# A change to a kernel

A Trainium2 kernel in raw Bass. Each change is traced through the code before it is run; then its result is given, and at the end why.

## The inputs

From the reference program:

~~~python
D_MODEL = 1024
BATCH = 1
SEQ = 1024
DEPTH = 1
DEC_BATCH = 8
DEC_SEQ = 1
PAST_LEN = 8192
PAGE_SIZE = 128
HG_DK = 64
HG_DV = 64
HG_HEADS = D_MODEL // 256
HG_KW = HG_HEADS * HG_DK
HG_WIDTH = HG_HEADS * HG_DV
HG_CHUNK = 16
MB_HEADDIM = 64
MB_HEADS = D_MODEL // 128
MB_DINNER = MB_HEADS * MB_HEADDIM
MB_GROUPS = 2
MB_DSTATE = 64
MB_CONV = 4
MB_CONV_DIM = MB_DINNER + 2 * MB_GROUPS * MB_DSTATE
MB_CHUNK = 128
RW_HEAD = 64
RW_HEADS = D_MODEL // 256
RW_WIDTH = RW_HEADS * RW_HEAD
RW_W_LORA = 32
RW_A_LORA = 32
RW_G_LORA = 64
RW_SHIFT_DIM = 3 * RW_WIDTH + RW_W_LORA + RW_A_LORA + RW_G_LORA
RW_GN_EPS = 64e-5
MIX_WIDTH = HG_WIDTH + MB_DINNER + RW_WIDTH
HG_IN = 2 * HG_KW + 2 * HG_WIDTH
MB_IN = MB_DINNER + MB_CONV_DIM + MB_HEADS
IN_DIM = HG_IN + MB_IN + RW_SHIFT_DIM
D_FF = ((8 * D_MODEL // 3 + 255) // 256) * 256
N_MOD = 6
RMS_EPS = 1e-6
kernel_name = "hymba_hgrn2_ssd_rwkv7_adaln_step"
~~~

The reference program's inputs, by name, type and shape:

~~~text
x_prompt: float32 [1, 1024, 1024]
x_sample: float32 [8, 1, 1024]
state_hgrn: float32 [1, 8, 4, 64, 64]
state_ssm: float32 [1, 8, 8, 64, 64]
state_conv: float32 [1, 8, 3, 768]
state_wkv: float32 [1, 8, 4, 64, 64]
state_shift: float32 [1, 8, 896]
c_prompt: float32 [1, 1024]
c_sample: float32 [8, 1024]
w_ada: float32 [1, 1024, 6144]
b_ada: float32 [1, 6144]
g_norm1: float32 [1, 1024]
w_in: float32 [1, 1024, 3208]
hg_lb_logits: float32 [1, 256]
hg_norm_g: float32 [1, 256]
mb_conv_w: float32 [1, 4, 768]
mb_conv_b: float32 [1, 768]
mb_dt_bias: float32 [1, 8]
mb_A_log: float32 [1, 8]
mb_D: float32 [1, 8]
mb_norm_g: float32 [1, 512]
rw_mu: float32 [1, 896]
rw_w0: float32 [1, 256]
rw_w2: float32 [1, 32, 256]
rw_a0: float32 [1, 256]
rw_a2: float32 [1, 32, 256]
rw_g2: float32 [1, 64, 256]
rw_k_k: float32 [1, 256]
rw_k_a: float32 [1, 256]
rw_r_k: float32 [1, 4, 64]
rw_ln_g: float32 [1, 256]
rw_ln_b: float32 [1, 256]
w_out: float32 [1, 1024, 1024]
g_norm2: float32 [1, 1024]
w_gate: float32 [1, 1024, 2816]
w_up: float32 [1, 1024, 2816]
w_down: float32 [1, 2816, 1024]
g_final: float32 [1024]
~~~

## The kernel

This version passes the check below. Parts that the changes do not touch are left out, as marked.

~~~python
from contextlib import ExitStack
import concourse.bass as bass
from concourse import mybir
F32 = mybir.dt.float32
F32R = mybir.dt.float32r
ALU = mybir.AluOpType
ACT = mybir.ActivationFunctionType
AX = mybir.AxisListType
P = 128
D = 1024
KT = D // P
SEQ = 1024
NS = 8
T = SEQ + NS
NCH = 3
CH = T // NCH
BLK = 128
NB = SEQ // BLK
HG0, MZ0, MX0, DT0, RW0 = 0, 1024, 1536, 2304, 2312
RW_DIM = 896
CONV_DIM = 768
# ... lines 22 to 26 left out
FCW = [384, 320, 328]
# ... lines 28 to 35 left out
HLEV = [1, 2, 4, 8, 16]
# ... lines 37 to 56 left out
RW_DVE = ['masked', 'inv0', 'inv1', 'inv2', 'inv3', 'inv4', 'inv5', 'W1', 'U0', 'S0', 'U1', 'S1']
# ... lines 58 to 60 left out
RWP_DVE = ['o', 'centred', 'out']
# ... lines 62 to 73 left out
PRE_DVE = ['nabs', 'dta', 'es', 'twice']
# ... lines 75 to 84 left out
def step(steps, name, b=0):
    return b * len(steps) + steps.index(name) + 1
def dense_plan():
    ada = [('ada', (g, k, h)) for g in (1, 2) for k in range(KT) for h in range(2)]
    rw = [('rw', t) for t in range(7)] + [('dt', 0)]
    mb = [('z', t) for t in range(4)] + [('hgg', t) for t in range(2)] + [('xbc', t) for t in range(6)]
    hg = [('hg', t) for t in range(6)]
# ... lines 92 to 121 left out
def kernel_program(nc, ins, outs):
    (y_p, y_s, hg_p, hg_s, ssm_p, ssm_s, conv_p, conv_s, wkv_p, wkv_s, shift_p, shift_s) = outs
    (x_prompt, x_sample, state_hgrn, state_ssm, state_conv, state_wkv, state_shift, c_prompt, c_sample, w_ada, b_ada,
     g_norm1, w_in, hg_norm_g, mb_conv_w, mb_conv_b, mb_dt_bias, mb_A_log, mb_D, mb_norm_g, rw_mu, rw_w0, rw_w2, rw_a0,
     rw_a2, rw_g2, rw_k_k, rw_k_a, rw_r_k, rw_ln_g, rw_ln_b, w_out, g_norm2, w_gate, w_up, w_down, g_final) = ins
# ... lines 127 to 140 left out
    QUANTA, FIRSTQ, LASTQ = [], {}, {}
# ... lines 142 to 154 left out
    SPLIT = [u for u, (k, _) in enumerate(UNITS) if k != 'ada']
    SIDX = {u: i for i, u in enumerate(SPLIT)}
    QP1 = LASTQ[SPLIT[sum(u < N1 for u in SPLIT) - 1]] + 1
# ... lines 158 to 163 left out
        kind, arg = UNITS[u]
# ... lines 165 to 176 left out
    EV = {'act': [], 'dve': [], 'ada': []}
    for q, (u, _) in enumerate(QUANTA):
        if UNITS[u][0] != 'ada' or UNITS[u][1][1:] == (KT - 1, 1):
            EV[evac_engine(q)].append(q)
    EVN = {q: i + (2 if e == 'ada' else 1) for e in EV for i, q in enumerate(EV[e])}
# ... lines 182 to 192 left out
    with ctx:
        def sem(name):
            return ctx.enter_context(nc.semaphore(name))
        lo = nc.sbuf_base
        hi = nc.sbuf_usable_end
        class Region:
            def __init__(self, base, limit):
                self.at, self.limit = -(-base // 64) * 64, limit
            def t(self, name, shape, dtype=F32, size=4):
                n = size
                for s in shape[1:]:
                    n *= s
                self.at = -(-self.at // 32) * 32
                out = nc.alloc_sbuf_tensor_at(name, shape, dtype, offset=self.at)
                self.at += n
                assert self.at <= self.limit, (name, self.at, self.limit)
                return out
        keep = Region(lo, hi)
        ident = keep.t("ident", [P, P])
        ones = keep.t("ones", [P, P])
        headsum = keep.t("headsum", [P, P])
        triu = keep.t("triu", [P, P])
# ... lines 215 to 219 left out
        DTZ = keep.t("DTZ", [P, 9, 8])
# ... lines 221 to 232 left out
        OMKA = keep.t("OMKA", [P, 2])
# ... lines 234 to 237 left out
        h_end = hreg.at
        p1 = Region(h_end, hi)
        WHI1 = [p1.t(f"WHI1_{i}", [P, KT, P], F32R) for i in range(NSPL1)]
        WLO1 = [p1.t(f"WLO1_{i}", [P, KT, P], F32R) for i in range(NSPL1)]
        MIX = p1.t("MIX", [P, KT, T])
        mix_end = p1.at
# ... lines 244 to 253 left out
        H1 = [p0b.t(f"H1_{i}", [P, KT, CH]) for i in range(2)]
        p0c = Region(h_at, h_end)
# ... lines 256 to 264 stand in the diff
        RS = p1.t("RS", [P, 2, BLK])
# ... lines 266 to 270 left out
        pr_at = -(-p1.at // 32) * 32
        PR = p1.t("PR", [P, 7, T + 1])
        arr_at = p1.at
# ... lines 274 to 294 left out
        ST = p1.t("ST", [P, 2, 64])
# ... lines 296 to 301 left out
        SHF = p1.t("SHF", [P, 7, NS])
        SCV = p1.t("SCV", [P, 6, 24])
        XL = p1.t("XL", [P, 6, 11])
        STG = [p1.t(f"STG{i}", [P, 3 + CH]) for i in range(2)]
        ACC = [p1.t(f"ACC{i}", [P, CH]) for i in range(1)]
        SGT = p1.t("SGT", [P, CH])
# ... lines 308 to 316 stand in the diff
        HE = r2.t("HE", [P, 2, BLK])
# ... lines 318 to 320 left out
        HBb = r2.t("HBb", [P, 2, BLK])
# ... lines 322 to 331 left out
        HD = r2.t("HD", [P, 6, 2, BLK])
        hw = Region(hw_at, r2.at)
        HSH = r2.t("HSH", [P, 5, 2, 64])
# ... lines 335 to 354 stand in the diff
        DTE = r2.t("DTE", [P, 9, 8])
        ACOL = r2.t("ACOL", [P, 8, 8])
        ES = r2.t("ES", [P, 8, 8])
        ED = r2.t("ED", [P, 8, 8])
        EDG = r2.t("EDG", [P, 8, 4])
        DTW = r2.t("DTW", [P, 2, 8, 2])
# ... lines 361 to 367 stand in the diff
        HAH = r2b.t("HAH", [P, KT, FCW[0]], F32R)
        HAL = r2b.t("HAL", [P, KT, FCW[0]], F32R)
# ... lines 370 to 385 stand in the diff
        SHB = r2b.t("SHB", [P, 6, NS])
        SHN = r2b.t("SHN", [P, 2, NS])
# ... lines 388 to 448 left out
        BK8 = [ctx.enter_context(nc.psum_tensor(f"bank{i}", [P, 512], F32)) for i in range(8)]
        def par(name, j=0, n=1):
            return PAR[:, COL[name] + j:COL[name] + j + n]
# ... lines 452 to 461 left out
        dense_done = sem("dense_done")
        evac = {'act': sem("evac_act"), 'dve': sem("evac_dve"), 'ada': sem("evac_ada")}
# ... lines 464 to 487 left out
        st_turned = sem("st_turned")
        dt_done = sem("dt_done")
        dt_read = sem("dt_read")
        conv_done = sem("conv_done")
        stg_out = [sem(f"stg_out{i}") for i in range(2)]
        acc_out = sem("acc_out")
# ... lines 494 to 496 left out
        rw_dve = sem("rw_dve")
        rw_pe = sem("rw_pe")
        rw_act = sem("rw_act")
        rwp_dve = sem("rwp_dve")
# ... lines 501 to 509 left out
        hs_in = sem("hs_in")
# ... lines 511 to 516 stand in the diff
        mbf_pe = sem("mbf_pe")
# ... lines 518 to 521 left out
        mb_dve = sem("mb_dve")
# ... lines 523 to 534 left out
        pre_dve = sem("pre_dve")
        pre_pe = sem("pre_pe")
        pre_act = sem("pre_act")
        pre_dma = sem("pre_dma")
# ... lines 539 to 560 left out
        silu_s = sem("silu_s")
        silu_m = sem("silu_m")
        xbs_ready = sem("xbs_ready")
# ... lines 564 to 569 left out
            def link(ins):
                count[0] += 1
                ins.then_inc(own, 1)
                eng.wait_ge(own, count[0])
            return link
        def end_phase(eng, k, wait=True):
            eng.drain().then_inc(phase, 1)
            if wait:
                eng.wait_ge(phase, 4 * (k + 1))
        def rws_at(engine):
            counter, steps = {'dve': (smp_dve, SMP_DVE), 'pe': (smp_pe, SMP_PE), 'act': (smp_act, SMP_ACT)}[engine]
            def at(name):
                return counter, steps.index(name) + 1
            return at
# ... lines 584 to 626 left out
        PLAN1 = []
# ... lines 628 to 648 left out
        left = list(range(q_rw_end, QP1))
        rw_list = [('rw_' + n, 0) for n in ('mix', 'lin', 'lora', 'gates', 'rs', 'decays', 'decay')]
        for b in range(NB):
            for n, at in (('turn1', b), ('mean', b - 1), ('turn2', b), ('var', b - 1), ('mix', b + 1), ('inv1', b),
                          ('out', b - 1), ('lin', b + 1), ('inv2', b), ('lora', b + 1), ('inv3', b), ('gates', b + 1),
                          ('inv4', b), ('rs', b + 1), ('decays', b + 1), ('inv5', b), ('decay', b + 1), ('fold', b),
# ... lines 655 to 662 stand in the diff
                if left:
                    q = left.pop(0)
                    PLAN1.extend([('split', i) for i in splits_at.get(q, []) if SPLIT[i] < N1])
                    PLAN1.append(('mm', q))
                    if q > q_rw_end:
                        PLAN1.append(('ev', q - 1))
        spread = []
        for item in rw_list:
# ... lines 671 to 675 left out
            if item[0] == 'rw_o' and spread[-1:] == [left[0] - 1 if left else QP1 - 1]:
                PLAN1.append(('ev', spread[-1] - 1))
                PLAN1.extend([('split', i) for i in splits_at.get(spread[-1], []) if SPLIT[i] < N1])
# ... lines 679 to 693 stand in the diff
# ... lines 694 to 753 left out
# ... lines 754 to 760 stand in the diff
                    continue
                PLAN2.append(item)
                if item == ('hg_att', 0):
# ... lines 764 to 770 stand in the diff
                    PLAN2.append(('mm', late.pop(0)))
# ... lines 772 to 787 left out
        while ffn:
            item = ffn.pop(0)
# ... lines 790 to 806 left out
        LO_BY = {}
        for arg in range(n1s):
            LO_BY[arg] = 'dve' if arg == 0 or FIRSTQ[SPLIT[arg - 1]] < q_rw_end else 'pool'
        for at, (what, arg) in enumerate(PLAN2):
# ... lines 811 to 834 left out
        def _(pool):
# ... lines 836 to 916 left out
            def stage_out(q):
# ... lines 918 to 922 left out
                cols = slice(c * CH, (c + 1) * CH)
# ... lines 924 to 938 stand in the diff
                elif what == 'dt':
# ... lines 940 to 953 stand in the diff
# ... lines 954 to 963 left out
            for t in range(6):
                pool.dma_start(XB[t][:, :], xbd[t]).then_inc(mb_loaded[t], 16)
            load_hg(1)
# ... lines 967 to 973 stand in the diff
# ... lines 974 to 980 left out
            for what, arg in PLAN2:
# ... lines 982 to 1060 left out
                elif what == 'mix_final':
                    pool.wait_ge(hg_dve, step(HG_DVE, 'out', NB - 1))
                    load_x(12, XTOK3)
                    load_x(13, XTOK3)
# ... lines 1065 to 1071 stand in the diff
                                           STF[64 * r:64 * r + 64, :, 64 * gr:64 * gr + 64]).then_inc(out_dma, 16)
# ... lines 1073 to 1085 left out
        def _(pe):
            mm = nc.tensor.matmul
            def turn(out, in_, n):
                return nc.tensor.transpose(out, in_, ident[0:n, 0:n])
# ... lines 1090 to 1242 left out
            def rw(stage, b):
# ... lines 1244 to 1361 left out
                elif stage == 'var':
                    pe.wait_ge(*VP('centred'))
                    head_sums(BK8[3][:, 2 * BLK:4 * BLK], MIX[:, 6:8, b * BLK:(b + 1) * BLK], BLK).then_inc(rwp_pe, 1)
# ... lines 1365 to 1367 left out
            def rws0():
                pe.wait_ge(rwf_dve, step(RWF_DVE, 'clamped', NB - 1))
# ... lines 1370 to 1386 stand in the diff
                elif what == 'spread':
                    part[:] = arg, 0
# ... lines 1389 to 1408 stand in the diff
                def A(name):
# ... lines 1410 to 1465 left out
            def mb(stage, b):
# ... lines 1467 to 1470 left out
                if stage == 'turn':
# ... lines 1472 to 1478 stand in the diff
                    for t in range(4):
# ... lines 1480 to 1482 left out
                    mm(M2[:, 0:P], XB[4][64:P, t_], XB[5][64:P, t_], start=True, stop=True).then_inc(mbf_pe, 1)
# ... lines 1484 to 1588 left out
            def y_last(i):
# ... lines 1590 to 1597 left out
                t, t0 = xtile(i)
                for k in range(KT):
# ... lines 1600 to 1609 stand in the diff
                elif what == 'half':
                    dense(*arg)
# ... lines 1612 to 1618 stand in the diff
                elif what[:3] == 'mb_':
# ... lines 1620 to 1633 left out
        def _(act):
# ... lines 1635 to 1637 left out
            def tables(name):
                if loaded[0] != name:
                    loaded[0] = name
                    a.preload_act_table_set(name)
            LN_EXP, LN_SET = 'natural_log_exp_and_others', 'natural_log'
            GATES_SET, SILU_SET = 'sigmoid_and_others', 'silu_and_others'
            HP = [slice(0, 64), slice(64, P)]
            def split_hi(i):
                u = SPLIT[i]
                nk = unit_k(u)
                act.wait_ge(raw_loaded[u % NRAW], 16 * (u // NRAW + 1))
                if SPREV[i] is not None:
                    act.wait_ge(dense_done, LASTQ[SPLIT[SPREV[i]]] + 1)
                a.copy(w_split(i)[0][:, 0:nk, :], RAW[u % NRAW][:, 0:nk, :]).then_inc(w_hi, 1)
# ... lines 1652 to 1811 left out
            def rw(stage, b):
# ... lines 1813 to 1858 left out
                elif stage == 'fold':
                    act.wait_ge(*T_('T1'))
                    a.copy(T1S[:, :, :].rearrange("p c t -> p (c t)"), BK8[5][:, 0:256]).then_inc(rw_act, 1)
                    act.wait_ge(*T_('PT'))
                    a.copy(PTS[:, :, :].rearrange("p c t -> p (c t)"), BK8[6][:, 0:256]).then_inc(rw_act, 1)
# ... lines 1864 to 1883 stand in the diff
                    act.wait_ge(pre_dma, 32)
                    a.activation(AEX[:, :], AEX[:, :], ACT.Exp).then_inc(pre_act, 1)
                    act.wait_ge(pre_dve, PRE_DVE.index('nabs') + 1)
                    link(a.activation(DTE[:, :, :], DTN[:, :, :], ACT.Exp))
                    a.activation(DTE[:, :, :], DTE[:, :, :], ACT.Ln, bias=1.0).then_inc(pre_act, 1)
                elif part == 'dta':
                    act.wait_ge(pre_dve, PRE_DVE.index('dta') + 1)
                    a.activation(DTE[:, :, :], DTA[:, :, :], ACT.Exp).then_inc(pre_act, 1)
# ... lines 1892 to 1907 stand in the diff
# ... lines 1908 to 1911 left out
            def hg(stage, b):
                def V(name):
                    return hg_dve, step(HG_DVE, name, b)
                def T_(name):
# ... lines 1916 to 1925 stand in the diff
                elif stage == 'att':
                    act.wait_ge(*T_('turned'))
                    a.copy(HVT[:, :, :].rearrange("p j t -> p (j t)"), BK8[0][:, 0:256])
                    a.copy(HKT[:, :, :].rearrange("p j t -> p (j t)"), BK8[0][:, 256:512]).then_inc(hg_act, 1)
                    act.wait_ge(hg_act, step(HG_ACT, 'turned', b))
                    if b == 0:
                        act.wait_ge(pre_pool, 1)
                    for s in range(4):
                        t = slice(32 * s, 32 * s + 32)
                        last = a.copy(HVD[t, :, s, :], HVT[t, :, :])
                    last.then_inc(hg_act, 1)
                elif stage == 'sq':
                    act.wait_ge(*T_('ssq'))
# ... lines 1939 to 1944 stand in the diff
# ... lines 1945 to 1959 left out
            def sample(what):
# ... lines 1961 to 2011 left out
                elif what == 'sm9':
                    tables(LN_EXP)
# ... lines 2014 to 2024 stand in the diff
# ... lines 2025 to 2051 left out
        def _(dve):
# ... lines 2053 to 2055 left out
            def split_lo(i):
                u = SPLIT[i]
                nk = unit_k(u)
                dve.wait_ge(w_hi, i + 1)
                if i and LO_BY[i - 1] != 'dve':
                    dve.wait_ge(w_lo, i)
                whi, wlo = w_split(i)
                v.tensor_tensor(wlo[:, 0:nk, :], RAW[u % NRAW][:, 0:nk, :], whi[:, 0:nk, :].bitcast(F32),
                                ALU.subtract).then_inc(w_lo, 1)
# ... lines 2065 to 2326 left out
                    link(v.tensor_scalar(kp[:, j, 0:w], sg[:, 2 + j, 0:w], par('rw_k_a', j), OMKA[:, j:j + 1],
                                         ALU.mult, ALU.add))
# ... lines 2329 to 2337 left out
            def rw(stage, b):
# ... lines 2339 to 2449 left out
                elif stage == 'out':
                    dve.wait_ge(rwp_act, step(RWP_ACT, 'var', b))
# ... lines 2452 to 2454 left out
                                               ALU.add)
# ... lines 2456 to 2500 stand in the diff
                    link(v.tensor_tensor(DTZ[:, :, :], DTZ[:, :, :], DTB[:, :].unsqueeze(1).broadcast_to([P, 9, 8]),
                                         ALU.add))
                    v.scalar_tensor_tensor(DTN[:, :, :], DTZ[:, :, :], -1.0, DTZ[:, :, :], ALU.mult, ALU.min).then_inc(
                        pre_dve, 1)
                elif part == 'dta':
                    dve.wait_ge(pre_act, PRE_ACT.index('soft') + 1)
                    link(v.scalar_tensor_tensor(DT[:, :, :], DTZ[:, :, :], 0.0, DTE[:, :, :], ALU.max, ALU.add))
                    v.scalar_tensor_tensor(DTA[:, :, :], DT[:, :, :], -1.0, AEX[:, :].unsqueeze(1).broadcast_to([P, 9, 8]),
# ... lines 2509 to 2516 stand in the diff
                    for i, src in enumerate((DT, DTE)):
                        v.tensor_copy(DTW[:, i, :, :], src[:, 8, :].unsqueeze(2).broadcast_to([P, 8, 2]))
                    for gr in range(2):
# ... lines 2520 to 2525 stand in the diff
            def hg_logf(hf, hk, hl, HB):
# ... lines 2527 to 2532 stand in the diff
                    last = v.scalar_tensor_tensor(MIX[:, j, cols], ho[:, j, :], par('hg_norm_g', j), MIX[:, j, cols],
                                                  ALU.mult, ALU.mult)
                last.then_inc(s, 1)
            def hg(stage, b):
# ... lines 2537 to 2547 left out
                elif stage == 'gate':
# ... lines 2549 to 2551 left out
                    hg_logf(HF, HK, HL, HB).then_inc(hgf_dve, 1)
# ... lines 2553 to 2567 stand in the diff
                    dve.wait_ge(hgf_act, step(HGF_ACT, 'exps', b))
# ... lines 2569 to 2613 left out
                elif stage == 'out':
                    dve.wait_ge(*A('rs'))
# ... lines 2616 to 2621 stand in the diff
                                                  ALU.add)
# ... lines 2623 to 2628 left out
            def mb(stage, b):
# ... lines 2630 to 2635 left out
                M0, M1, M2 = BK8[4:7]
# ... lines 2637 to 2670 left out
            def sample(what):
# ... lines 2672 to 2777 left out
                elif what == 'sm8':
# ... lines 2779 to 2782 left out
                    v.tensor_tensor(SYS[:, :, :], SYS[:, :, :], MIX[:, 2:6, SEQ:T], ALU.mult).then_inc(ms_dve, 1)
                elif what == 'sm9':
# ... lines 2785 to 2795 stand in the diff
                elif what[:3] == 'mb_':
                    mb(what[3:], arg)
                elif what in SAMPLES:
                    sample(what)
                elif what == 'mix_final':
                    dve.wait_ge(fin_pe, 2)
                    v.tensor_copy(STF[:, :, :].rearrange("p a x -> p (a x)"), BK8[0][:, 0:256]).then_inc(fin_dve, 1)
                elif what == 'x':
                    x_half(9 + arg, *xtile(arg))
# ... lines 2805 to 2824 left out
def kernel(**inputs):
# ... lines 2826 to 2830 left out
    for name in IN_NAMES:
        arr = np.ascontiguousarray(inputs[name])
        arrays[f"in_{name}"] = arr
        args.append(nc.dram_tensor(f"in_{name}", arr.shape, mybir.dt.from_np(arr.dtype), kind="ExternalInput").ap())
# ... lines 2835 to 2838 left out
~~~

## The check

Each version is built for the chip and then run in the instruction-level simulator with its race detector on. The run must end, and the outputs must be finite and agree with the reference within bounds. A version can fail by a data race, a semaphore race, a deadlock, NaN or inf, wrong values, a read of memory that it has not written, or a refusal by the build. The simulator fills memory that was never written with NaN and refuses most reads of bytes that still belong to an earlier tile.

## Change 1, to the kernel above

~~~diff
--- before.py
+++ after.py
@@ -256,9 +256,12 @@
         XTOK = [p0c.t(f"XTOK_{i}", [P, D]) for i in range(9)]
         C9 = p0c.t("C9", [9, 2, D])
         XSQ = p0c.t("XSQ", [P, D])
+        mx_at = p1.at
         MX = p1.t("MX", [P, 7, BLK])
+        la_at = p1.at
         LA = p1.t("LA", [P, 3, BLK])
         SG = p1.t("SG", [P, 4, BLK])
+        gt_at = p1.at
         GT2 = [p1.t(f"GT{i}", [P, 2, BLK]) for i in range(2)]
         KK = p1.t("KK", [P, 2, BLK])
         T2 = p1.t("T2", [P, 2, BLK])
@@ -308,9 +311,9 @@
         SCT = Region(ar_at, ar_end).t("SCT", [3 * NS, CONV_DIM])
         SHT = Region(ar_at + 4 * CONV_DIM, ar_end).t("SHT", [NS, RW_DIM])
         DTF = Region(ar_at + 4 * (CONV_DIM + RW_DIM), ar_end).t("DTF", [8, T])
-        FST, FSH, FCV = [nc.alloc_sbuf_tensor_at(n, shape, F32, offset=-(-(pr_at + 4 * t * (T + 1)) // 32) * 32)
-                         for t, (n, shape) in enumerate((("FST", [64, 2, P]), ("FSH", [9, RW_DIM]),
-                                                         ("FCV", [11, CONV_DIM])))]
+        FST = Region(pr_at, arr_at).t("FST", [64, 2, P])
+        FSH = Region(mx_at, la_at).t("FSH", [9, RW_DIM])
+        FCV = Region(la_at, gt_at).t("FCV", [11, CONV_DIM])
         r2 = Region(h_at, h_end)
         HB0 = r2.t("HB0", [P, 6, BLK])
         HN = r2.t("HN", [P, 2, BLK])
@@ -335,20 +338,7 @@
         HO = r2.t("HO", [P, 2, BLK])
         HT = r2.t("HT", [P, 2, BLK])
         HR = r2.t("HR", [P, 2, BLK])
-        mw_at = r2.at
-        XD = r2.t("XD", [P, 8, 64])
-        XDE = r2.t("XDE", [P, 8, 64])
-        BT = r2.t("BT", [P, P])
-        CBM = r2.t("CBM", [P, 2, P])
-        SEG = r2.t("SEG", [P, 8, P])
-        MM = r2.t("MM", [P, 8, P])
-        E2 = r2.t("E2", [P, 4, P])
-        CE = r2.t("CE", [P, 4, P])
-        mw = Region(mw_at, r2.at)
-        STt = r2.t("STt", [P, 4, 64])
-        YS = r2.t("YS", [P, 4, BLK])
-        T4 = r2.t("T4", [P, 4, BLK])
-        RM = r2.t("RM", [P, 2, BLK])
+        XB = [r2.t(f"XB{t}", [P, T]) for t in range(6)]
         DT = r2.t("DT", [P, 9, 8])
         DTA = r2.t("DTA", [P, 9, 8])
         DTN = r2.t("DTN", [P, 9, 8])
@@ -361,7 +351,6 @@
         DTB = r2.t("DTB", [P, 8])
         AEX = r2.t("AEX", [P, 8])
         XTOK3 = [hw.t(f"XTOK3_{i}", [P, D]) for i in range(2)]
-        w1 = Region(h_end, mix_end - 4 * KT * T)
         r2b = Region(mix_end, hi)
         XTA = r2b.t("XTA", [P, KT, FCW[0]])
         ha_at = r2b.at
@@ -370,16 +359,24 @@
         ha = Region(ha_at, r2b.at)
         XTOK2 = [ha.t(f"XTOK2_{i}", [P, D]) for i in range(2)]
         ADT2 = ha.t("ADT2", [P, 512])
-        sf_at = r2b.at
         SGF = [r2b.t(f"SGF{i}", [P, FCW[0]]) for i in range(2)]
         GU = [r2b.t(f"GU{i}", [P, FCW[0]]) for i in range(2)]
         SQT = [r2b.t(f"SQT{i}", [P, FCW[0]]) for i in range(2)]
         SSA = r2b.t("SSA", [P, FCW[0]])
         RBA = r2b.t("RBA", [P, FCW[0]])
-        sf = Region(sf_at, r2b.at)
-        PSG = [w1.t("PSG0", [P, T]), sf.t("PSG1", [P, T])]
         xb_at = r2b.at
-        XB = [r2b.t(f"XB{t}", [P, T]) for t in range(6)]
+        XD = r2b.t("XD", [P, 8, 64])
+        XDE = r2b.t("XDE", [P, 8, 64])
+        BT = r2b.t("BT", [P, P])
+        CBM = r2b.t("CBM", [P, 2, P])
+        SEG = r2b.t("SEG", [P, 8, P])
+        MM = r2b.t("MM", [P, 8, P])
+        E2 = r2b.t("E2", [P, 4, P])
+        CE = r2b.t("CE", [P, 4, P])
+        STt = r2b.t("STt", [P, 4, 64])
+        YS = r2b.t("YS", [P, 4, BLK])
+        T4 = r2b.t("T4", [P, 4, BLK])
+        RM = r2b.t("RM", [P, 2, BLK])
         XTB = Region(xb_at, r2b.at).t("XTB", [P, KT, FB])
         XBS = r2b.t("XBS", [P, 6, NS])
         STF = r2b.t("STF", [P, 2, P])
@@ -511,6 +508,8 @@
         out_dma = sem("out_dma")
         fin_pe = sem("fin_pe")
         fin_dve = sem("fin_dve")
+        fin_act = sem("fin_act")
+        xb_act = sem("xb_act")
         hgf_dve = sem("hgf_dve")
         hgf_act = sem("hgf_act")
         mbf_dve = sem("mbf_dve")
@@ -655,8 +654,13 @@
                           ('seq0', b), ('seq1', b), ('o', b)):
                 if 0 <= at < NB:
                     rw_list.append(('rw_' + n, at))
-        rw_list += [('rw_' + n, NB - 1) for n in ('mean', 'var', 'out')]
+        rw_end = [('rw_' + n, NB - 1) for n in ('mean', 'var', 'out')]
         BEHIND = {'turn1': 1, 'turn2': 1, 'lin': 1, 'gates': 1, 'rs': 1, 'decay': 1}
+        ENTRY = {'mean': [('ev', QP1 - 1)],
+                 'inv2': [('fin_shift', 0)], 'inv3': [('fin_conv', 0), ('hg_logits', 0)], 'inv4': [('pre', 'nabs')],
+                 'fold': [('hg_gate', 0), ('hg_low', 0), ('xsilu', 0)], 'seq0': [('pre', 'dta')],
+                 'o': [('hg_high', 0), ('pre', 'es'), ('fin_state', 0)]}
+        TAIL = {'mean': [('hg_levels', 0)], 'out': [('pre', 'twice')]}
         silu = list(range(3 * 6))
         def fill1(n):
             for _ in range(n):
@@ -679,15 +683,16 @@
             if item == ('rw_gates', NB - 1):
                 PLAN1.append(('rws0', 0))
             fill1(BEHIND.get(item[0][3:], 0))
+            if item[1] == NB - 1 or item == ('rw_mean', NB - 2):
+                PLAN1.extend(ENTRY.get(item[0][3:], []))
             if item[0] in ('rw_lin', 'rw_inv2', 'rw_lora', 'rw_inv3') and silu and (
-                    item[1] >= (4 if item[0] in ('rw_lin', 'rw_lora') else 3)):
+                    item[1] >= 3 and item[1] < (NB if item[0] in ('rw_lin', 'rw_lora') else NB - 1)):
                 PLAN1.append(('silu', silu.pop(0)))
-        assert not silu
-        fill1(len(left))
-        PLAN1.append(('ev', QP1 - 1))
-        PLAN1.append(('rw_final', 0))
-        PLAN2 = [('pre', 'nabs'), ('hg_logits', 0), ('pre', 'dta'), ('hg_gate', 0), ('pre', 'es'), ('xsilu', (0, 3)),
-                 ('hg_levels', 0), ('pre', 'twice'), ('xsilu', (3, 6))]
+        assert not silu and not left
+        for item in rw_end:
+            PLAN1.append(item)
+            PLAN1.extend(TAIL.get(item[0][3:], []))
+        PLAN2 = []
         late = list(range(QP1, QP2))
         ffn = [('mixsplit', 0), ('split', n1s), ('split', n1s + 1), ('pause', 0)]
         queued, later = [], []
@@ -754,7 +759,7 @@
         FILL = {'hg_att': 2, 'mb_decay': 2, 'hg_o': 2, 'mb_prod': 2, 'mb_turn': 2, 'hg_levels': 2}
         for b in range(NB):
             items = [('hg_att', b), ('hg_state', b), ('mb_decay', b), ('hg_o', b), ('hg_logits', b + 1), ('mb_prod', b),
-                     ('hg_sq', b), ('hg_gate', b + 1), ('mb_turn', b + 1), ('mb_sq', b), ('hg_out', b),
+                     ('hg_sq', b), ('hg_gate', b + 1), ('hg_low', b + 1), ('hg_high', b + 1), ('mb_turn', b + 1), ('mb_sq', b), ('hg_out', b),
                      ('hg_levels', b + 1), ('mb_out', b), ('hg_x', b)]
             for item in items:
                 if item[1] == NB or (item[0] == 'hg_x' and b > 2):
@@ -764,7 +769,7 @@
                     PLAN2.append(('mb_turn', 0))
                 if b > 2:
                     fill(FILL.get(item[0], 0))
-                elif item[0] not in ('hg_logits', 'hg_out', 'hg_x') and late:
+                elif item[0] not in ('hg_logits', 'hg_gate', 'hg_low', 'hg_out', 'hg_x') and late:
                     group, part, half = UNITS[QUANTA[late[0]][0]][1]
                     if (part, half) == (0, 0) and group > 1:
                         PLAN2.append(('adt', group - 1))
@@ -924,15 +929,6 @@
                 if kind == 'xbc':
                     pool.wait_ge(conv_done, r + 1)
                     pool.dma_start(xbd[t, :, cols], ACC[0][:, :]).then_inc(acc_out, 16)
-            def rw_final(_):
-                pool.wait_ge(fin_dve, 1)
-                pool.dma_start(wkv_p[0, 0].rearrange("(j h) v k -> v j h k", h=2),
-                               FST[:, :, :].rearrange("v j (h k) -> v j h k", h=2)).then_inc(out_dma, 16)
-                pool.dma_start(shift_p[0], FSH[0:1, :]).then_inc(out_dma, 16)
-                pool.dma_start(shift_s[0], FSH[1:9, :]).then_inc(out_dma, 16)
-                pool.dma_start(conv_p[0, 0], FCV[0:3, :]).then_inc(out_dma, 16)
-                pool.dma_start(conv_s[0, :, 2, :], FCV[3:11, :]).then_inc(out_dma, 16)
-                pool.dma_start(conv_s[0, :, 0:2, :], state_conv[0, :, 1:3, :]).then_inc(out_dma, 16)
             for what, arg in PLAN1:
                 if what == 'ev':
                     stage_out(arg)
@@ -940,14 +936,12 @@
                     pool.wait_ge(dt_read, 1)
                 elif what == 'split' and LO_BY[arg] == 'pool':
                     split_rest(arg)
-                elif what == 'rw_final':
-                    rw_final(arg)
-            pool.wait_ge(acc_out, 16 * 18)
+            pool.wait_ge(dense_done, QP1)
+            pool.dma_start(DTB[:, :], mb_dt_bias.broadcast_to([P, 8])).then_inc(pre_dma, 16)
+            pool.dma_start(AEX[:, :], mb_A_log.broadcast_to([P, 8])).then_inc(pre_dma, 16)
             for s in range(2):
                 pool.wait_ge(stg_out[s], 16 * 9)
-            end_phase(pool, 1)
-            pool.dma_start(DTB[:, :], mb_dt_bias.broadcast_to([P, 8])).then_inc(pre_dma, 16)
-            pool.dma_start(AEX[:, :], mb_A_log.broadcast_to([P, 8])).then_inc(pre_dma, 16)
+            pool.wait_ge(acc_out, 16 * 18)
             def load_hg(b):
                 if b >= 2:
                     pool.wait_ge(hg_pe, step(HG_PE, 'att', b - 2))
@@ -967,7 +961,16 @@
             link(g.memset(HSH[:, :, :, :], 0.0))
             link(g.memset(HAD[:, :, :], 0.0))
             link(g.memset(HVD[:, :, :, :], 0.0))
+            end_phase(pool, 1)
             g.memset(STt[:, :, :], 0.0).then_inc(pre_pool, 1)
+            pool.wait_ge(fin_act, 3)
+            pool.dma_start(wkv_p[0, 0].rearrange("(j h) v k -> v j h k", h=2),
+                           FST[:, :, :].rearrange("v j (h k) -> v j h k", h=2)).then_inc(out_dma, 16)
+            pool.dma_start(shift_p[0], FSH[0:1, :]).then_inc(out_dma, 16)
+            pool.dma_start(shift_s[0], FSH[1:9, :]).then_inc(out_dma, 16)
+            pool.dma_start(conv_p[0, 0], FCV[0:3, :]).then_inc(out_dma, 16)
+            pool.dma_start(conv_s[0, :, 2, :], FCV[3:11, :]).then_inc(out_dma, 16)
+            pool.dma_start(conv_s[0, :, 0:2, :], state_conv[0, :, 1:3, :]).then_inc(out_dma, 16)
             pool.wait_ge(out_dma, 6 * 16)
             pool.dma_start(SHB[:, :, :], hgd[:, :, SEQ:T].rearrange("t p c -> p t c")).then_inc(hs_in, 16)
             pool.wait_ge(pre_dve, PRE_DVE.index('twice') + 1)
@@ -1065,7 +1068,7 @@
                     for h in range(2):
                         pool.dma_start(hg_p[0, 0].rearrange("(j h) k v -> h k j v", h=2)[h],
                                        HSH[64 * h:64 * h + 64, 4, :, :]).then_inc(out_dma, 16)
-                    pool.wait_ge(fin_dve, 2)
+                    pool.wait_ge(fin_dve, 1)
                     for r in range(2):
                         for gr in range(2):
                             pool.dma_start(ssm_p[0, 0].rearrange("(g a r) p n -> g r p a n", g=2, a=2)[gr, r],
@@ -1370,17 +1373,30 @@
                 pe.wait_ge(*rws_at('dve')('squared'))
                 pe.wait_ge(*rws_at('act')('lora_in'))
                 lora(NS, SLA, ST2).then_inc(smp_pe, 1)
-            def rw_final():
-                pe.wait_ge(rwp_dve, step(RWP_DVE, 'out', NB - 1))
-                pe.wait_ge(*rws_at('dve')('clamped'))
-                pe.wait_ge(*rws_at('act')('rs'))
+            def fin_shift():
+                pe.wait_ge(evac['act'], EVN[QP1 - 1])
+                pe.wait_ge(rw_dve, step(RW_DVE, 'inv1', NB - 1))
+                for t in range(7):
+                    last = turn(BK8[t // 4][0:9, (t % 4) * P:(t % 4) * P + P], PR[:, t, SEQ:SEQ + 9], P)
+                last.then_inc(fin_pe, 1)
+            def fin_conv():
+                pe.wait_ge(conv_done, 18)
+                pe.wait_ge(fin_act, 1)
+                for t in range(6):
+                    last = turn(BK8[t // 4][0:11, (t % 4) * P:(t % 4) * P + P], XL[:, t, :], P)
+                last.then_inc(fin_pe, 1)
+            def fin_state():
+                pe.wait_ge(rw_dve, step(RW_DVE, 'S1', NB - 1))
+                pe.wait_ge(fin_act, 2)
                 for j in range(2):
-                    turn(BK8[3][0:64, j * P:(j + 1) * P], ST[:, j, :], P)
-                for t in range(7):
-                    turn(BK8[4 + t // 4][0:9, (t % 4) * P:(t % 4) * P + P], PR[:, t, SEQ:SEQ + 9], P)
-                for t in range(6):
-                    last = turn(BK8[6 + t // 4][0:11, (t % 4) * P:(t % 4) * P + P], XL[:, t, :], P)
+                    last = turn(BK8[0][0:64, j * P:(j + 1) * P], ST[:, j, :], P)
                 last.then_inc(fin_pe, 1)
+            def pre():
+                pe.wait_ge(pre_dve, PRE_DVE.index('dta') + 1)
+                pe.wait_ge(rw_dve, step(RW_DVE, 'inv1', NB - 1))
+                mm(BK8[2][:, 0:64], triu[:, :], DTA[:, 0:8, :].rearrange("p b h -> p (b h)"), start=True, stop=True)
+                mm(BK8[2][:, 64:128], ones[:, :], DTA[:, 0:8, :].rearrange("p b h -> p (b h)"), start=True,
+                   stop=True).then_inc(pre_pe, 1)
             for what, arg in PLAN1:
                 if what == 'mm':
                     dense(arg)
@@ -1389,20 +1405,21 @@
                 elif what == 'dt':
                     rw_init()
                     dt_proj()
-                elif what[:3] == 'rw_' and what != 'rw_final':
+                elif what[:3] == 'rw_':
                     rw(what[3:], arg)
                 elif what == 'rws0':
                     rws0()
-                elif what == 'rw_final':
-                    rw_final()
+                elif what == 'fin_shift':
+                    fin_shift()
+                elif what == 'fin_conv':
+                    fin_conv()
+                elif what == 'fin_state':
+                    fin_state()
+                elif what == 'pre' and arg == 'dta':
+                    pre()
             end_phase(pe, 1)
             H0, H1 = BK8[0:2]
             M0, M1, M2 = BK8[4:7]
-            def pre():
-                pe.wait_ge(pre_dve, PRE_DVE.index('dta') + 1)
-                mm(M0[:, 0:64], triu[:, :], DTA[:, 0:8, :].rearrange("p b h -> p (b h)"), start=True, stop=True)
-                mm(M0[:, 64:128], ones[:, :], DTA[:, 0:8, :].rearrange("p b h -> p (b h)"), start=True,
-                   stop=True).then_inc(pre_pe, 1)
             def hg(stage, b):
                 def V(name):
                     return hg_dve, step(HG_DVE, name, b)
@@ -1472,7 +1489,7 @@
                     if b:
                         pe.wait_ge(mb_dve, step(MB_DVE, 'S', b - 1))
                     else:
-                        pe.wait_ge(silu_m, 24)
+                        pe.wait_ge(xb_act, 6)
                         pe.wait_ge(pre_dve, PRE_DVE.index('es') + 1)
                         pe.wait_ge(pre_act, PRE_ACT.index('ed') + 1)
                     t_ = slice(b * BLK, (b + 1) * BLK)
@@ -1600,10 +1617,7 @@
                     last = turn(BK8[YB[2 * (i % 2) + k // 4]][0:n, (k % 4) * P:(k % 4 + 1) * P], t[:, k, t0:t0 + n], P)
                 last.then_inc(y_turned, 1)
             for what, arg in PLAN2:
-                if what == 'pre':
-                    if arg == 'dta':
-                        pre()
-                elif what == 'mm':
+                if what == 'mm':
                     dense(arg)
                 elif what == 'adt':
                     ada_turn(arg)
@@ -1612,7 +1626,7 @@
                 elif what == 'sum':
                     chunk_sum(arg)
                 elif what == 'x':
-                    pe.wait_ge(fin_dve, 2)
+                    pe.wait_ge(fin_dve, 1)
                     turn_x(9 + arg, XTOK3)
                 elif what[:3] == 'hg_':
                     hg(what[3:], arg)
@@ -1864,20 +1878,6 @@
                 elif stage == 'var':
                     act.wait_ge(rwp_pe, step(RWP_PE, 'var', b))
                     var_scale(BLK).then_inc(rwp_act, 1)
-            for what, arg in PLAN1:
-                if what == 'split':
-                    split_hi(arg)
-                elif what == 'ev':
-                    bring_out(arg)
-                elif what == 'silu':
-                    tables(GATES_SET)
-                    if arg:
-                        act.wait_ge(silu_m, arg)
-                    a.activation(SGT[:, :], MIX[:, arg // 3, (arg % 3) * CH:(arg % 3 + 1) * CH],
-                                 ACT.Sigmoid).then_inc(silu_s, 1)
-                elif what[:3] == 'rw_' and what != 'rw_final':
-                    rw(what[3:], arg)
-            end_phase(act, 1)
             def pre(part):
                 tables(LN_EXP)
                 if part == 'nabs':
@@ -1892,16 +1892,24 @@
                 elif part == 'es':
                     act.wait_ge(pre_dve, PRE_DVE.index('es') + 1)
                     a.activation(ES[:, :, :], ES[:, :, :], ACT.Exp)
-                    a.activation(ED[:, :, :].rearrange("p b h -> p (b h)"), BK8[4][:, 64:128], ACT.Exp).then_inc(pre_act, 1)
-            def x_gate(t0, t1):
-                tables(GATES_SET)
-                for t in range(t0, t1):
+                    a.activation(ED[:, :, :].rearrange("p b h -> p (b h)"), BK8[2][:, 64:128], ACT.Exp).then_inc(pre_act, 1)
+            def x_silu():
+                tables(SILU_SET)
+                for t in range(6):
                     act.wait_ge(mb_loaded[t], 16)
-                    if t >= 2:
-                        act.wait_ge(silu_m, 18 + t - 1)
-                    a.activation(PSG[t % 2][:, :], XB[t][:, :], ACT.Sigmoid).then_inc(silu_s, 1)
-                if t1 == 6:
-                    tables(LN_EXP)
+                    a.activation(XB[t][:, :], XB[t][:, :], ACT.Silu).then_inc(xb_act, 1)
+            def fin(stage):
+                if stage == 'shift':
+                    act.wait_ge(fin_pe, 1)
+                    a.copy(FSH[:, 0:512], BK8[0][0:9, :])
+                    a.copy(FSH[:, 512:896], BK8[1][0:9, 0:384]).then_inc(fin_act, 1)
+                elif stage == 'conv':
+                    act.wait_ge(fin_pe, 2)
+                    a.copy(FCV[:, 0:512], BK8[0][0:11, :])
+                    a.copy(FCV[:, 512:768], BK8[1][0:11, 0:256]).then_inc(fin_act, 1)
+                elif stage == 'state':
+                    act.wait_ge(fin_pe, 3)
+                    a.copy(FST[:, :, :].rearrange("v j k -> v (j k)"), BK8[0][0:64, 0:256]).then_inc(fin_act, 1)
             def soft(he, hn, hl):
                 link(a.activation(he[:, :, :], hn[:, :, :], ACT.Exp))
                 return a.activation(hl[:, :, :], he[:, :, :], ACT.Ln, bias=1.0)
@@ -1916,10 +1924,13 @@
                     return hg_pe, step(HG_PE, name, b)
                 if stage == 'logits':
                     act.wait_ge(hgf_dve, step(HGF_DVE, 'nabs', b))
+                    tables(LN_EXP)
                     soft(HE, HN, HL).then_inc(hgf_act, 1)
                 elif stage == 'gate':
                     act.wait_ge(hgf_dve, step(HGF_DVE, 'logf', b))
                     a.activation(HK[:, :, :], HK[:, :, :], ACT.Exp).then_inc(hgf_act, 1)
+                elif stage == 'high':
+                    tables(LN_EXP)
                     act.wait_ge(hgf_dve, step(HGF_DVE, 'diffs', b))
                     a.activation(HX2[b % 2][:, :, :], HBb[:, :, :], ACT.Exp)
                     a.activation(HD[:, :, :, :], HD[:, :, :, :], ACT.Exp).then_inc(hgf_act, 1)
@@ -1939,6 +1950,28 @@
                     ssq_scale(BLK, BK8[1], HR, 64).then_inc(hg_act, 1)
                 elif stage == 'x':
                     x_half(9 + b, *xtile(b))
+            for what, arg in PLAN1:
+                if what == 'split':
+                    split_hi(arg)
+                elif what == 'ev':
+                    bring_out(arg)
+                elif what == 'silu':
+                    tables(GATES_SET)
+                    if arg:
+                        act.wait_ge(silu_m, arg)
+                    a.activation(SGT[:, :], MIX[:, arg // 3, (arg % 3) * CH:(arg % 3 + 1) * CH],
+                                 ACT.Sigmoid).then_inc(silu_s, 1)
+                elif what[:3] == 'rw_':
+                    rw(what[3:], arg)
+                elif what[:3] == 'hg_':
+                    hg(what[3:], arg)
+                elif what == 'pre':
+                    pre(arg)
+                elif what == 'xsilu':
+                    x_silu()
+                elif what[:4] == 'fin_':
+                    fin(what[4:])
+            end_phase(act, 1)
             def mb(stage, b):
                 def V(name):
                     return mb_dve, step(MB_DVE, name, b)
@@ -2014,11 +2047,7 @@
                     act.wait_ge(*ms_at('pe')('ssq'))
                     ssq_scale(NS, S, SRM, 256).then_inc(ms_act, 1)
             for what, arg in PLAN2:
-                if what == 'pre':
-                    pre(arg)
-                elif what == 'xsilu':
-                    x_gate(*arg)
-                elif what == 'adt':
+                if what == 'adt':
                     ada_act(arg)
                 elif what[:3] == 'hg_':
                     hg(what[3:], arg)
@@ -2456,45 +2485,6 @@
                     link(last)
                     link(v.tensor_tensor(OS, OS, BON, ALU.add))
                     v.tensor_tensor(MO, OS, GT2[b % 2][:, :, :], ALU.mult).then_inc(rwp_dve, 1)
-            def rw_final():
-                dve.wait_ge(fin_pe, 1)
-                v.tensor_copy(FST[:, :, :].rearrange("v j k -> v (j k)"), BK8[3][0:64, 0:256])
-                v.tensor_copy(FSH[:, 0:512], BK8[4][0:9, :])
-                v.tensor_copy(FSH[:, 512:896], BK8[5][0:9, 0:384])
-                v.tensor_copy(FCV[:, 0:512], BK8[6][0:11, :])
-                v.tensor_copy(FCV[:, 512:768], BK8[7][0:11, 0:256]).then_inc(fin_dve, 1)
-            for what, arg in PLAN1:
-                if what == 'split':
-                    if LO_BY[arg] == 'dve':
-                        split_lo(arg)
-                elif what == 'ev':
-                    bring_out(arg)
-                elif what == 'silu':
-                    x = MIX[:, arg // 3, (arg % 3) * CH:(arg % 3 + 1) * CH]
-                    dve.wait_ge(silu_s, arg + 1)
-                    v.tensor_tensor(x, x, SGT[:, :], ALU.mult).then_inc(silu_m, 1)
-                elif what == 'dt':
-                    dve.wait_ge(st_turned, 1)
-                    v.tensor_copy(SCV[:, :, :].rearrange("p t c -> p (t c)"), BK8[3][:, 0:144])
-                    v.tensor_copy(SHF[:, :, :].rearrange("p t c -> p (t c)"), BK8[3][:, 160:216])
-                    link(v.tensor_scalar(OMKA[:, :], par('rw_k_a', 0, 2), -1.0, 1.0, ALU.mult, ALU.add))
-                    dve.wait_ge(dt_done, 1)
-                    v.tensor_copy(DTZ[:, :, :].rearrange("p b h -> p (b h)"), BK8[4][:, 0:72]).then_inc(dt_read, 1)
-                    dve.wait_ge(dt_read, 1)
-                elif what[:3] == 'rw_' and what != 'rw_final':
-                    rw(what[3:], arg)
-                elif what == 'rw_final':
-                    rw_final()
-            end_phase(dve, 1)
-            def x_gate(t0, t1):
-                for t in range(t0, t1):
-                    dve.wait_ge(silu_s, 18 + t + 1)
-                    v.tensor_tensor(XB[t][:, :], XB[t][:, :], PSG[t % 2][:, :], ALU.mult).then_inc(silu_m, 1)
-                if t1 == 6:
-                    dve.wait_ge(silu_m, 24)
-                    for t in range(6):
-                        last = v.tensor_copy(XBS[:, t, :], XB[t][:, SEQ:T])
-                    last.then_inc(xbs_ready, 1)
             def pre(part):
                 if part == 'nabs':
                     dve.wait_ge(pre_dma, 32)
@@ -2509,8 +2499,8 @@
                                            ALU.mult, ALU.mult).then_inc(pre_dve, 1)
                 elif part == 'es':
                     dve.wait_ge(pre_pe, 1)
-                    link(v.tensor_copy(ACOL[:, :, :].rearrange("p b h -> p (b h)"), BK8[4][:, 0:64]))
-                    v.tensor_tensor(ES[:, :, :].rearrange("p b h -> p (b h)"), BK8[4][:, 64:128],
+                    link(v.tensor_copy(ACOL[:, :, :].rearrange("p b h -> p (b h)"), BK8[2][:, 0:64]))
+                    v.tensor_tensor(ES[:, :, :].rearrange("p b h -> p (b h)"), BK8[2][:, 64:128],
                                     ACOL[:, :, :].rearrange("p b h -> p (b h)"), ALU.subtract).then_inc(pre_dve, 1)
                 elif part == 'twice':
                     dve.wait_ge(pre_act, PRE_ACT.index('ed') + 1)
@@ -2520,6 +2510,10 @@
                         last = v.tensor_copy(EDG[HP[gr], :, :], ED[HP[gr], :, 4 * gr:4 * gr + 4])
                     last.then_inc(pre_dve, 1)
                     dve.wait_ge(pre_dve, PRE_DVE.index('twice') + 1)
+                    dve.wait_ge(xb_act, 6)
+                    for t in range(6):
+                        last = v.tensor_copy(XBS[:, t, :], XB[t][:, SEQ:T])
+                    last.then_inc(xbs_ready, 1)
             def hg_nabs(hn, HB):
                 f = HB[:, 2:4, :]
                 return v.scalar_tensor_tensor(hn[:, :, :], f, -1.0, f, ALU.mult, ALU.min)
@@ -2527,6 +2521,13 @@
                 f = HB[:, 2:4, :]
                 link(v.scalar_tensor_tensor(hf[:, :, :], f, 0.0, hl[:, :, :], ALU.min, ALU.subtract))
                 return v.tensor_tensor(hk[:, :, :], hf[:, :, :], f, ALU.subtract)
+            def hg_diffs(lv):
+                n = HLEV[lv]
+                x = HBb[:, :, :].rearrange("p j t -> p (j t)").rearrange("p (b e r) -> p b e r", e=2, r=n)
+                d = HD[:, lv, :, :].rearrange("p j t -> p (j t)").rearrange("p (b e r) -> p b e r", e=2, r=n)
+                ref = x[:, :, 0, n - 1:n].broadcast_to([P, BLK // n, n])
+                v.tensor_tensor(d[:, :, 0, :], ref, x[:, :, 0, :], ALU.subtract)
+                v.tensor_tensor(d[:, :, 1, :], x[:, :, 1, :], ref, ALU.subtract)
             def hg_out(ho, hr, cols, s):
                 link(v.tensor_tensor(ho[:, :, :], ho[:, :, :], hr[:, :, :], ALU.mult))
                 for j in range(2):
@@ -2553,15 +2554,13 @@
                     dve.wait_ge(hgf_dve, step(HGF_DVE, 'logf', b))
                     for j in range(2):
                         link(v.tensor_tensor_scan(HBb[:, j, :], CM32[:, :], HF[:, j, :], 0.0, ALU.mult, ALU.add))
-                    cum = HBb[:, :, :].rearrange("p j t -> p (j t)")
-                    for lv, n in enumerate(HLEV):
-                        x = cum.rearrange("p (b e r) -> p b e r", e=2, r=n)
-                        d = HD[:, lv, :, :].rearrange("p j t -> p (j t)").rearrange("p (b e r) -> p b e r", e=2, r=n)
-                        nb = 2 * BLK // (2 * n)
-                        ref = x[:, :, 0, n - 1:n].broadcast_to([P, nb, n])
-                        v.tensor_tensor(d[:, :, 0, :], ref, x[:, :, 0, :], ALU.subtract)
-                        v.tensor_tensor(d[:, :, 1, :], x[:, :, 1, :], ref, ALU.subtract)
-                    x = cum.rearrange("p (b r) -> p b r", r=32)
+                elif stage == 'low':
+                    for lv in range(2):
+                        hg_diffs(lv)
+                elif stage == 'high':
+                    for lv in range(2, len(HLEV)):
+                        hg_diffs(lv)
+                    x = HBb[:, :, :].rearrange("p j t -> p (j t)").rearrange("p (b r) -> p b r", r=32)
                     v.tensor_tensor(HD[:, 5, :, :].rearrange("p j t -> p (j t)").rearrange("p (b r) -> p b r", r=32),
                                     x[:, :, 31:32].broadcast_to([P, 8, 32]), x, ALU.subtract).then_inc(hgf_dve, 1)
                 elif stage == 'levels':
@@ -2616,6 +2615,31 @@
                     hg_out(HO, HR, slice(b * BLK, (b + 1) * BLK), hg_dve)
                 elif stage == 'x':
                     x_half(9 + b, *xtile(b))
+            for what, arg in PLAN1:
+                if what == 'split':
+                    if LO_BY[arg] == 'dve':
+                        split_lo(arg)
+                elif what == 'ev':
+                    bring_out(arg)
+                elif what == 'silu':
+                    x = MIX[:, arg // 3, (arg % 3) * CH:(arg % 3 + 1) * CH]
+                    dve.wait_ge(silu_s, arg + 1)
+                    v.tensor_tensor(x, x, SGT[:, :], ALU.mult).then_inc(silu_m, 1)
+                elif what == 'dt':
+                    dve.wait_ge(st_turned, 1)
+                    v.tensor_copy(SCV[:, :, :].rearrange("p t c -> p (t c)"), BK8[3][:, 0:144])
+                    v.tensor_copy(SHF[:, :, :].rearrange("p t c -> p (t c)"), BK8[3][:, 160:216])
+                    link(v.tensor_scalar(OMKA[:, :], par('rw_k_a', 0, 2), -1.0, 1.0, ALU.mult, ALU.add))
+                    dve.wait_ge(dt_done, 1)
+                    v.tensor_copy(DTZ[:, :, :].rearrange("p b h -> p (b h)"), BK8[4][:, 0:72]).then_inc(dt_read, 1)
+                    dve.wait_ge(dt_read, 1)
+                elif what[:3] == 'rw_':
+                    rw(what[3:], arg)
+                elif what[:3] == 'hg_':
+                    hg(what[3:], arg)
+                elif what == 'pre':
+                    pre(arg)
+            end_phase(dve, 1)
             def mb_skip(ys, x, ybank):
                 for t in range(4):
                     last = v.scalar_tensor_tensor(ys[:, t, :], x(t), par('mb_D', t), ybank(t), ALU.mult,
@@ -2785,11 +2809,7 @@
                     dve.wait_ge(*ms_at('act')('rs'))
                     mb_out(SYS, SRM, slice(SEQ, T), ms_dve)
             for what, arg in PLAN2:
-                if what == 'pre':
-                    pre(arg)
-                elif what == 'xsilu':
-                    x_gate(*arg)
-                elif what == 'adt':
+                if what == 'adt':
                     modulate(arg)
                 elif what[:3] == 'hg_':
                     hg(what[3:], arg)
~~~

### Trace

1. Hunks in order.
 - Layout: FST, FSH, FCV move (FSH onto MX, FCV onto LA+SG, FST stays at `pr_at`). XB moves into `r2`; XD..RM move into `r2b` at `xb_at`; PSG, `w1`, `sf`, `mw` go.
 - Semaphores `fin_act` and `xb_act` are added.
 - PLAN1: `rw_end`, ENTRY and TAIL place `fin_*`, `pre`, `xsilu` and the first `hg_*` items; the silu window changes. PLAN2 starts empty and gains `hg_low`, `hg_high`.
 - Pool: `rw_final` goes; loads and memsets move before `end_phase(pool, 1)`; output DMAs wait `fin_act` 3; the ssm store waits `fin_dve` 1 instead of 2.
 - PE: three `fin_*` functions in banks 0 and 1, `pre` in bank 2; `mb_turn` waits `xb_act` 6; `x` waits `fin_dve` 1.
 - ACT: `x_silu`, `fin`, split `hg` stages. DVE: `rw_final` and `x_gate` go, `hg_diffs` is added.

2. Space in `r2`. Removed: XD and XDE 2048 each, BT 512, CBM 1024, SEG and MM 4096 each, E2 and CE 2048 each, STt 1024, YS and T4 2048 each, RM 1024: 24064 bytes. Added: XB, 6*1032*4 = 24768. Growth is 704 bytes; the base and limit depend on unseen lines. `r2b` shrinks by the same amount. XTB must fit 24064; with FB = 648 it would take 20736, but FB is not printed.

3. FSH: 896*4 = 3584 bytes against MX 7*128*4 = 3584, an exact fit. FCV: 3072 against LA 1536 + SG 2048. FST: 1024 bytes in PR's 28924. All fit.

4. Does FSH overwrite live MX bytes? Block 7's `mix`, `lin`, `gates` and `decay` all come in loop trip b = 6. ACT's copy follows `fin_pe` 1, whose PE side waits `rw_dve` at `inv1`, NB-1, which stands later in DVE's list than those stages. ACT runs `lin` before `fin_shift`. For the printed lists the reuse is ordered.

5. Silu count: `lin` and `lora` for blocks 3..7 give 5 + 5; `inv2` and `inv3` for blocks 3..6 give 4 + 4. The total is 18, so `assert not silu` holds exactly. `not left` and `ev` of QP1-1 at `('rw_mean', NB-2)` depend on the spread lines left out, so they cannot be settled.

6. Writes of `r2` before the phase barrier: could they hit the dense operand still in that region? Pool first runs `pool.wait_ge(dense_done, QP1)`, then DTB, AEX, XB and the memsets. ACT and DVE reach DTN and DTE through `pre_dma` 32. XB is loaded after `pool.wait_ge(acc_out, 16 * 18)`, that is, 288, so the scratch data has landed. STt, now in `r2b`, is cleared after `end_phase(pool, 1)`. These hold on the printed lines.

7. `xb_act`: ACT increments once per XB tile; PE's `mb_turn` 0 waits 6. DVE waits `xb_act` 6 before copying XBS, and all later DVE work follows it. Silu in place has one input, one output and the same bytes, which is legal.

8. `hg` split: `low` and `high` read HBb after linked scans, and `high`'s last instruction alone increments `hgf_dve`. DVE instructions finish in order on a strict FIFO queue, so ACT's `diffs` wait covers both. ACT's `gate` now ends after the HK exponential and `high` carries the rest, keeping the `hgf_act` order.

9. The `fin` counters. `fin_act`: shift 1, conv 2, state 3, matching Pool's 3. `fin_dve`: DVE's `rw_final` used to supply 1 and `mix_final` 2; now `mix_final` supplies 1, and both Pool and PE waits have become 1. Consistent.

10. `fin_pe`: the old PE `rw_final` had a single `last.then_inc(fin_pe, 1)`, so value 2 came from the final state transposes. The new PE has three increments in PLAN1: `fin_shift` 1, `fin_conv` 2, `fin_state` 3. The next, for the final state, makes 4.

11. Does the reader follow? DVE's `mix_final` stands after the last hunk and is untouched: `dve.wait_ge(fin_pe, 2)` and then `v.tensor_copy(STF[...], BK8[0][:, 0:256])`. Value 2 is reached at `fin_conv`, during PLAN1, long before any engine is in PLAN2. This wait now holds nothing.

12. Could something else order that copy? PE's `mix_final` body is left out, but its increment must be there: the old wait for 2 had only one other printed source. The producing transposes write bank 0, the bank DVE copies. A PE wait on an earlier DVE result orders PE behind DVE, not this copy behind PE. DVE's loop shows no other wait between items. The Trainium skill's architecture page says that engines run in parallel and meet only through semaphores.

13. Consequence: DVE can read bank 0, columns 0..255, while PE writes it, or before. The PSUM page calls two engines on one bank and quadrant at once a collision. Bank 0 already holds earlier results, so the read is of written bytes rather than unwritten ones. `fin_dve` 1 then lets Pool store STF too early as well. Nothing waits for ever: the stale threshold only passes sooner. All `fin_pe` increments come from PE in order, so no increment race stands out.

14. Weighing: the earlier rearrangements close where printed; the fill count and space remain partly unseen. The stale `fin_pe` threshold is present on every schedule. The expected result is an unordered PE write and DVE read of bank 0 in `mix_final`, reported as a data race before the outputs are compared.

Verdict before the run: it fails with a data race (chance of passing: 7 in 100).

### Result

The version failed with a data race.

~~~text
PsumBankConflict: PSUM bank conflict (core 0): PE WRITE(bank0) and the earlier DVE READ(bank0) both use PSUM bank 0, partitions 0-31, and nothing orders them: the earlier instruction is DVE instruction #1432 and engine PE is only synchronized with DVE instructions through #1431.
Prior Instruction I-18807 : DVE TensorCopy wait:S[fin_pe]>=2 out=[dt.float32@STF_221_set:[[256, 128], [1, 256]]] in=[dt.float32@bank0_set:[[512, 128], [1, 256]]]  update:S[fin_dve]++1
Current Instruction I-8026 :  PE Matmult wait:S[mb_dve]>=48 out=[dt.float32@bank0_set:[[512, 128], [1, 128]]] in=[dt.float32@ident_49_set:[[128, 128], [1, 128]], dt.float32@STt_215_set:[[256, 128], [1, 128]]] start_tensor_calc=True stop_tensor_calc=True is_transpose=True tile_size=(128, 128) tile_position=(0, 0) 
  F
~~~

## Trying a fix

Steps 10 to 13 found this fault. The message's DVE TensorCopy into STF still waits fin_pe for 2, which fin_conv now reaches, so it runs before the PE transpose of STt into bank0. Three increments precede the final state's, so the wait must count 4.

~~~diff
--- before.py
+++ after.py
@@ -2819,5 +2819,5 @@
                     sample(what)
                 elif what == 'mix_final':
-                    dve.wait_ge(fin_pe, 2)
+                    dve.wait_ge(fin_pe, 4)
                     v.tensor_copy(STF[:, :, :].rearrange("p a x -> p (a x)"), BK8[0][:, 0:256]).then_inc(fin_dve, 1)
                 elif what == 'x':
~~~

With the threshold at 4, the DVE copy follows the last STt transpose, and fin_dve 1 again tells Pool and PE that STF is ready and bank 0 is read. A deadlock would need a missing fourth increment; the old wait for 2 shows that mix_final likely supplies it. The remaining risk is a second fault behind the race, in the left-out spread lines, the space of the moved tiles or the order of reused bytes; the run did reach the late mix_final, which speaks against most of these. Chance of passing: 88 in 100.

The patched version passed the check.

The patched version passed, so the run confirms the threshold of 4 in the simulator; it was not run on a chip. The patch cures the fault: DVE's copy now waits for the final transposes. It gives up no part of the change and adds no order beyond what the copy needs. The forecast guessed at the left-out fourth increment in PE's `mix_final`; that the wait for 4 ended bears it out.

## Why change 1 failed

The rule that decides: two engines that use one PSUM bank and quadrant need an order between them, and a wait gives one only if its count cannot be reached before the increment that it is meant to follow. The PSUM page of the Trainium skill calls such an overlap a hardware error. Before the change, 2 was the count of the final state transposes, which protected this copy. A chip is harmed too: STF can take old bank contents, which Pool then stores to `ssm_p`; this was not run on a chip.

The trace in hindsight. Steps 10 to 13 decided it and hold. Recounted and right: 24064 and 24768 bytes, growth 704, FSH 3584, silu 5 + 5 + 4 + 4 = 18.

Step 12 inferred the increment in PE's `mix_final` from left-out lines; the passing wait for 4 supports it. Step 2's space and the `not left` half of step 5's assert rested on unseen lines; that the program was built and reached the simulator settles both. Step 4 tested FSH over MX but left FCV over LA and SG untested; the patched version, which keeps that layout, closes it for the simulator.

To carry over. When a change adds or removes increments of a semaphore, as when it splits one producer into several, recount the value at every wait that comes after them, in lines outside the diff as well; here a wait for 2 was met two increments too early.
